# A change to a kernel

A Trainium2 kernel in raw Bass. Each change is traced through the code before it is run; then its result is given, and at the end why.

## The inputs

From the reference program:

~~~python
D_MODEL = 1024
BATCH = 1
SEQ = 1024
DEPTH = 1
DEC_BATCH = 8
DEC_SEQ = 1
PAST_LEN = 8192
PAGE_SIZE = 128
CHUNK = 128
A_WIDTH = D_MODEL
A_HEADS = 8
A_HEAD_DIM = A_WIDTH // A_HEADS
B_WIDTH = D_MODEL
B_GROUPS = 8
CONV_W = 3
FFN_HIDDEN = ((8 * D_MODEL // 3 + 255) // 256) * 256
EPS = 1e-6
IN_COLS = 2 * A_WIDTH + 3 * B_WIDTH + 2 * D_MODEL
SPLITS = (A_WIDTH, 2 * A_WIDTH, 2 * A_WIDTH + B_WIDTH, 2 * A_WIDTH + 2 * B_WIDTH,
          2 * A_WIDTH + 3 * B_WIDTH, 2 * A_WIDTH + 3 * B_WIDTH + D_MODEL)
kernel_name = "hybrid_sgu_shortconv_decoder_step"
_drawn_inputs = setup_inputs
def setup_inputs(seed: int = 0) -> dict:
    key = jax.random.key(seed)
    ks = jax.random.split(key, 24)
    f32 = jnp.float32
    nrm = lambda k, shape, s: (jax.random.normal(k, shape, f32) * s)
    gain = lambda k, shape: (1.0 + 0.05 * jax.random.normal(k, shape, f32))
    return {
        "x_prompt": nrm(ks[0], (BATCH, SEQ, D_MODEL), 1.0),
        "x_sample": nrm(ks[1], (DEC_BATCH, DEC_SEQ, D_MODEL), 1.0),
        "state_conv": nrm(ks[2], (DEPTH, DEC_BATCH, CONV_W - 1, B_WIDTH), 0.5),
        "mix_pre_g": gain(ks[3], (DEPTH, D_MODEL)),
        "mix_post_g": gain(ks[4], (DEPTH, D_MODEL)),
        "w_in": nrm(ks[5], (DEPTH, D_MODEL, IN_COLS), D_MODEL ** -0.5),
        "sgu_ln_g": gain(ks[6], (DEPTH, A_WIDTH)),
        "sgu_ln_b": nrm(ks[7], (DEPTH, A_WIDTH), 0.02),
        "w_s": nrm(ks[8], (DEPTH, A_HEADS, CHUNK, CHUNK), CHUNK ** -0.5),
        "b_s": 1.0 + nrm(ks[9], (DEPTH, A_HEADS, CHUNK), 0.1),
        "conv_w": nrm(ks[10], (DEPTH, CONV_W, B_WIDTH), CONV_W ** -0.5),
        "w_a_out": nrm(ks[11], (DEPTH, A_WIDTH, D_MODEL), A_WIDTH ** -0.5),
        "w_b_out": nrm(ks[12], (DEPTH, B_WIDTH, D_MODEL), B_WIDTH ** -0.5),
        "w_o": nrm(ks[13], (DEPTH, D_MODEL, D_MODEL), D_MODEL ** -0.5),
        "ffn_pre_g": gain(ks[14], (DEPTH, D_MODEL)),
        "ffn_post_g": gain(ks[15], (DEPTH, D_MODEL)),
        "w_gate": nrm(ks[16], (DEPTH, D_MODEL, FFN_HIDDEN), D_MODEL ** -0.5),
        "w_up": nrm(ks[17], (DEPTH, D_MODEL, FFN_HIDDEN), D_MODEL ** -0.5),
        "w_down": nrm(ks[18], (DEPTH, FFN_HIDDEN, D_MODEL), FFN_HIDDEN ** -0.5),
    }
def setup_inputs(seed=0):
    import zlib
    import numpy as np
    out = dict(_drawn_inputs(seed))
    spreads = {}
    factors = {'sgu_ln_b': 2.875}
    for name, (base, spread) in spreads.items():
        noise = np.random.default_rng([zlib.crc32(name.encode()), seed]).standard_normal(out[name].shape)
        drawn = base * np.exp(spread * noise) if base else spread * noise
        out[name] = __import__('jax').numpy.asarray(drawn.astype(out[name].dtype))
    for name, factor in factors.items():
        out[name] = (out[name] * factor).astype(out[name].dtype)
    return out
~~~

## The kernel

This version passes the check below. Parts that the changes do not touch are left out, as marked.

~~~python
from contextlib import ExitStack
import numpy as np
import concourse.bass as bass
from concourse import mybir
D = 1024
SEQ = 1024
NS = 8
KT = D // 128
FFN = 2816
EPS = 1e-6
SEED = float(0x5F3759DF - (1 << 22) - (1 << 30))
CS = 258
CP = 260
TOK = 4 * CS
MP = KT // 2
J = FFN // 256
COL_U, COL_V, COL_B, COL_C, COL_X, COL_RA, COL_RB = (i * D for i in range(7))
X, Y, Z, W = 0, 1, 2, 3
PBANK = [Z, W, Y, X, Z, Y, X]
PLAIN_BANK = [Z, W, Y, X]
# ... lines 21 to 34 left out
B_U, B_C, B_RA, B_RB, B_A, B_B, B_F = 0, 4, 16, 20, 24, 28, 32
# ... lines 36 to 38 left out
B_D = B_F + 2 * J
B_END = B_D + 3 * MP
# ... lines 41 to 44 left out
both, only = slice(0, 2), (slice(0, 1), slice(1, 2))
RUNS = [(b, both) for b in range(B_F)]
# ... lines 47 to 49 left out
R_LAST = len(RUNS) - 2
BASE, FIRST_RUN, LAST_RUN, SIDX = [0], {}, {}, []
for r, (b, _) in enumerate(RUNS):
    BASE.append(BASE[-1] + (4 if b in QORDER else 7))
    FIRST_RUN.setdefault(b, r)
    LAST_RUN[b] = r
    SIDX.append((SIDX[-1] if SIDX else 0) + (b not in QORDER))
# ... lines 57 to 66 left out
LOADS = [STAGE[:b + 1].count(STAGE[b]) for b in range(B_END)]
def done(run, i):
    return BASE[run] + i + 1
def used(b, pos):
    run = LAST_RUN[b]
    if b not in QORDER:
        return done(run, pos)
    return done(run, max(i for i, n in enumerate(QORDER[b]) if n // 2 == pos // 2))
def places(b):
    if b == B_UP0:
        return [3, 4, 5, 6]
    return [0, 1, 2, 3] if b in QORDER else list(range(7)) if b > B_UP0 else TURNED
def freed(b, pos):
    place = places(b)[pos]
    if b == B_F + 2:
        return used(B_UP0, place - 3) if place >= 3 else done(FIRST_RUN[B_F], 0)
    if b - 1 in QORDER and place >= 4:
        return BASE[FIRST_RUN[b - 1]]
# ... lines 85 to 90 stand in the diff
def ht_set(j):
    return (1, 0)[j] if j < 2 else j
def h_order(mp):
    return QORDER[B_B] if mp == 0 else (0, 3, 1, 2)
def slots_of(b):
    return SLOTS_A if b < B_B else SLOTS_M if b < B_F else SLOTS_B if b < B_D else SLOTS_D[(b - B_D) // MP]
def quarter_slot(b, q):
    return SLOT_A[q] if b < B_B else SLOT_M[q] if b < B_F else q + 4
# ... lines 99 to 110 left out
def build(nc, x_prompt, x_sample, state_conv, mix_pre_g, mix_post_g, w_in, sgu_ln_g, sgu_ln_b, w_s,
# ... lines 112 to 115 left out
    MUL, ADD, SUB = ALU.mult, ALU.add, ALU.subtract
    AX = mybir.AxisListType.X
# ... lines 118 to 125 left out
    with ctx:
        def sem(name):
            return ctx.enter_context(nc.semaphore(name))
# ... lines 129 to 165 left out
        s_a = at("s_a", sa_at, [128, 2, CS])
        s_bc = at("s_bc", sb_at, [128, 2, 2, CS])
        s_b, s_c = s_bc[:, 0], s_bc[:, 1]
# ... lines 169 to 196 left out
        ps = ctx.enter_context(nc.psum_tensor("ps", [128, 8, 512], f32))
        def reg(r, gs):
            return ps[:, 2 * r + gs.start:2 * r + gs.stop, 0:CS]
        def slot(s, part, gs=both, kp=slice(0, MP)):
            return tp[:, s, part, gs, kp, 0:CS]
        def slot_f(s, part, gs=both, kp=slice(0, MP)):
# ... lines 203 to 205 left out
        def slot_v(s, part, gs=both, kp=slice(0, MP)):
# ... lines 207 to 296 left out
        prod_done = sem("prod_done")
        s1_done, u1_done, u2_done, u3_done = sem("s1_done"), sem("u1_done"), sem("u2_done"), sem("u3_done")
        c11_done, c22_done, c12_done, c21_done = sem("c11_done"), sem("c22_done"), sem("c12_done"), sem("c21_done")
# ... lines 300 to 313 left out
        gate_in, h_ready = [sem(f"gate_in{n}") for n in range(4)], sem("h_ready")
        h_hi, h_lo = sem("h_hi"), sem("h_lo")
        o_in = [sem(f"o_in{m}") for m in range(KT)]
        o_hi, o_lo = sem("o_hi"), sem("o_lo")
        o_full, o_sq, o_scaled, o_packed = sem("o_full"), sem("o_sq"), sem("o_scaled"), sem("o_packed")
        post_in, pre2_in = sem("post_in"), sem("pre2_in")
        res_in, x1_saved = [sem("res_in0"), sem("res_in1")], sem("x1_saved")
        x1_done, x1_sq, x1n_ready, x1n_turned, x1n_kept = sem("x1_done"), sem("x1_sq"), sem("x1n_ready"), sem("x1n_turned"), sem("x1n_kept")
        f_hi, f_lo, ft_sum, ft_hi, ft_lo = sem("f_hi"), sem("f_lo"), sem("ft_sum"), sem("ft_hi"), sem("ft_lo")
# ... lines 323 to 329 stand in the diff
        y_out, y_packed, y_rooted, y_scaled, y_pool = sem("y_out"), sem("y_packed"), sem("y_rooted"), sem("y_scaled"), sem("y_pool")
        block = ctx.enter_context(nc.Block())
        def rows_of(t):
            return 128 if t < 8 else NS
        @block.tensor
        def _(pe):
            def three(outs, w_h, w_l, x_h, x_l, first, last):
                ins = None
                for n, (w, x) in enumerate(((w_h, x_h), (w_h, x_l), (w_l, x_h))):
                    for o, xc in zip(outs, x):
                        ins = pe.matmul(o, w, xc, start=first and n == 0, stop=last and n == 2)
# ... lines 341 to 368 left out
            def wv_products(i, x, w, k, first, last):
                for n in range(2):
                    ins = pe.matmul(ps[0:rows_of(V_TILES[i]), 2 * (i % 2) + n, :], x, w[:, k, 512 * n:512 * n + 512], start=first, stop=last)
# ... lines 372 to 443 left out
            def half(r, i, pair, ready=None):
# ... lines 445 to 447 left out
                for a in range(2):
                    pos = 2 * (n // 2) + a
                    pe.wait_ge(w_lo, lo_at(b, pos))
                    if ready:
                        pe.wait_ge(*ready(2 * a + n % 2))
# ... lines 453 to 458 left out
                ins.then_inc(prod_done, 1)
            def bank_free(r, pair):
                b = RUNS[r][0]
                if b in QORDER:
                    if b in BY_ACT:
                        pe.wait_ge(pl_act, PL_ACT[r] + PLAIN_BANK.index(pair) + 1)
                    else:
                        pe.wait_ge(pl_dve, PL_DVE[r] + PLAIN_BANK.index(pair) + 1)
                else:
                    pe.wait_ge({Z: u2_done, W: c22_done, Y: c12_done, X: c21_done}[pair], SIDX[r])
# ... lines 469 to 475 stand in the diff
                elif p == 6:
                    pe.wait_ge(u1_done, SIDX[r])
                elif RUNS[r - 1][0] != b:
                    bank_free(r - 1, PBANK[p])
                pair, s = PBANK[p], slots_of(b)[p]
                outs = [ps[:, 2 * pair + c, 0:CS] for c in range(gs.start, gs.stop)]
                w_h, w_l = w_ring(b, p)
                for kp in range(kps(b)):
                    ins = three(outs, w_h[:, kp], w_l[:, kp],
                                *([tp[:, s, part, n, kp, 0:CS] for n in range(gs.start, gs.stop)] for part in range(2)),
                                kp == 0, kp == kps(b) - 1)
                ins.then_inc(prod_done, 1)
            pe.wait_ge(smp_spread, 8)
            pe.wait_ge(v_gelu, 8)
            half(0, 0, Y)
            pe.wait_ge(v_gelu, 9)
            half(0, 1, X)
            pe.wait_ge(bias_ready, 1)
            pe.wait_ge(v_norm, 9)
            mix(0, Z)
            half(0, 2, W)
            pe.wait_ge(mix_out, 1)
            half(0, 3, Z)
            pe.wait_ge(pl_act, 2)
            mix(1, Y)
            mix(2, X)
            pe.wait_ge(pl_act, 4)
            half(1, 0, Z)
            pe.wait_ge(mix_out, 3)
            mix(3, X)
            half(1, 1, W)
            pe.wait_ge(mix_out, 2)
            half(1, 2, Y)
            pe.wait_ge(pl_act, 5)
            mix(4, Z)
            pe.wait_ge(mix_out, 4)
            half(1, 3, X)
            pe.wait_ge(pl_act, 6)
            mix(5, W)
            for r in (2, 3):
                for p in range(7):
# ... lines 517 to 521 left out
                    if r == 2 and p == 5:
                        pe.wait_ge(u2_done, 1)
                        mix(6, Z)
                        pe.wait_ge(c22_done, 1)
                        mix(7, W)
            for r in range(B_C, B_A):
                for p in range(7):
# ... lines 529 to 531 left out
                    if r == B_RA + 1 and p == 5:
                        pe.wait_ge(tail_ready, KT)
                        pe.wait_ge(c22_done, SIDX[r])
                        pe.transpose(ps[0:(2 + NS) * KT, 2 * W, 0:128], tail[:, :, :].rearrange("p j m -> p (j m)"), ident[:, :]) \
# ... lines 536 to 580 left out
            for j, k in enumerate(O_LOADS):
                for i, pair in ((0, Z), (1, Y)):
# ... lines 583 to 585 left out
            for i in range(2, 9):
                if i == 2:
                    bank_free(B_F - 1, X)
                    bank_free(B_F - 1, W)
                    pe.wait_ge(o_packed, 17)
                elif i == 3:
# ... lines 592 to 599 left out
            r = FIRST_RUN[B_F]
            for i in range(4):
                if i == 0:
                    pe.wait_ge(o_scaled, 7)
                elif i == 1:
# ... lines 605 to 618 left out
            for r in range(r + 4, R_LAST):
                b = RUNS[r][0]
                for p in range(7):
                    if b == B_F + 2 and p in (1, 3, 4, 6):
                        pe.wait_ge(ft_lo, (1, 3, 4, 6).index(p) + 1)
                    if b in (B_D, B_D + MP, B_D + 2 * MP):
                        pe.wait_ge(t_lo, 7 * ((b - B_D) // MP) + p + 1)
# ... lines 626 to 654 left out
            for p in range(7):
                product(R_LAST, p)
            for p in range(7):
                product(R_LAST + 1, p)
                if p == 3:
                    pe.wait_ge(c22_done, SIDX[R_LAST])
                    y_total(0)
            pe.wait_ge(c21_done, SIDX[R_LAST])
            for n, u in enumerate(Y_ORDER):
                if n == 4:
                    y_total(1)
                for v in (2 * n, 2 * n + 1):
                    if 3 <= v < 6:
                        pe.wait_ge((u2_done, c12_done, c21_done)[v - 3], SIDX[R_LAST + 1])
                    turn_y(v, u)
        @block.sync
        def _(sp):
# ... lines 672 to 681 left out
            def load(b):
                if b < B_C:
                    src = columns(w_in[0], COL_U + 256 * b)
                elif b < B_RA:
                    src = columns(w_in[0], (COL_C, COL_X, COL_B)[(b - B_C) % 3] + 256 * ((b - B_C) // 3))
                elif b < B_A:
                    src = columns(w_in[0], (COL_RA, COL_RB)[(b - B_RA) // MP] + 256 * (b % MP))
                elif b < B_F:
                    src = columns((w_a_out, w_b_out)[(b - B_A) // MP][0], 256 * (b % MP))
                elif b < B_D:
                    src = columns((w_gate, w_up)[(b - B_F) % 2][0], 256 * ((b - B_F) // 2))
                else:
                    src = columns(w_down[0], 256 * ((b - B_D) % MP), 2 * K_FIRST[(b - B_D) // MP], 2 * kps(b))
# ... lines 695 to 701 left out
                elif b == B_F + 3:
                    sp.wait_ge(x1n_ready, 9)
                    sp.wait_ge(x1_saved, 16 * 9)
                elif b >= 2:
# ... lines 706 to 760 left out
            def bt_load(t):
                sp.wait_ge(ht_saved[t], 16 * MP)
                sp.wait_ge(prod_done, done(B_B - 1, 3 + t))
                sp.dma_start(slot_f(SLOT_M[4 + t], 1), bt_dram[t]).then_inc(total_in[t], 16)
            def gate_load(b, parts=None):
                for i, n in enumerate(parts or (QORDER[b - 1] if b - 1 in QORDER else SPILL)):
                    if b == B_A:
                        sp.wait_ge(q_saved[n], 16 * 3 * MP)
                    elif b - 1 in QORDER:
# ... lines 770 to 788 left out
            for b in range(B_A, B_F):
                if b == B_A + 1:
                    sp.wait_ge(prod_done, BASE[B_A + 1])
# ... lines 792 to 794 left out
                if b == B_B - 1:
                    for i, n in enumerate((3, 0, 2)):
                        sp.wait_ge(prod_done, done(b, i))
# ... lines 798 to 800 left out
            def o_load(m):
                if m == 0:
                    sp.wait_ge(w_lo, HI_AT[B_F - 1])
                else:
                    sp.wait_ge(prod_done, done(B_F - 1, {2: 1, 1: 3, 3: 4, 4: 4, 5: 5, 6: 6, 7: 6}[m]))
# ... lines 806 to 850 left out
            def operand_load(n, src, counted, s, free):
                kp = kps(B_D + MP * n)
                sp.wait_ge(prod_done, free)
# ... lines 854 to 863 left out
            EARLY = (B_D - 5, B_D + 1, B_D + MP + 1)
            for b in range(B_F + 2, B_END):
                last = b + 1 in (B_D, B_D + MP, B_D + 2 * MP)
                if b + 2 < B_END:
                    load(b + 2)
                r, j, n = LAST_RUN[b], (b - B_F) // 2, (b + 1 - B_D) // MP
                spills = b < B_D and (b - B_F) % 2
                if last:
                    total_load(n, 1, done(r, 0))
                    row_load(n, 2, done(r, 1))
                if spills:
                    spill_hidden(j, 0)
                if last:
                    total_load(n, 3, done(r, 2))
                    total_load(n, 4, done(r, 3))
                if spills:
                    spill_hidden(j, 1)
                if last:
                    row_load(n, 5, done(r, 4))
                if spills:
                    spill_hidden(j, 2)
                if last:
                    total_load(n, 6, done(r, 5))
# ... lines 887 to 896 left out
                if b in EARLY:
                    n = EARLY.index(b)
                    row_load(n, 0, BASE[LAST_RUN[(B_UP0, B_D - 1, B_D + MP - 1)[n]] + 1])
# ... lines 900 to 906 left out
            def y_store(v):
# ... lines 908 to 914 left out
                else:
                    b, gg, cols = y_tile(u)
                    first = 256 * (2 * gg + b) + cols.start
                    dst, rows = y_prompt[0, first:first + 128, columns], 128
                sp.dma_start(dst, y_rows[u][0:rows, columns]).then_inc(y_out, 16)
            sp.wait_ge(prod_done, BASE[FIRST_RUN[B_D + 2 * MP]])
# ... lines 921 to 926 left out
            sp.wait_ge(prod_done, done(R_LAST, 2))
            x1_load(6)
            x1_load(7)
            sp.wait_ge(prod_done, done(R_LAST, 5))
# ... lines 931 to 938 left out
        def _(pool):
# ... lines 940 to 945 left out
            for part, (smp, ready) in enumerate(((smp_hi, xn_hi_done), (smp_lo, xn_lo_done))):
                pool.wait_ge(ready, 1)
# ... lines 948 to 977 left out
            for part, ready in enumerate((h_hi, h_lo)):
                pool.wait_ge(ready, 16)
# ... lines 980 to 985 left out
            def sum_square(e):
                if e not in FIRST_SQUARES:
# ... lines 988 to 993 left out
                    pool.tensor_tensor(total, total, ysq(n % 2)[:, gs], ADD).then_inc(y_added, 1)
            for b in range(B_F + 2, B_END):
                if b > B_D + 2 * MP:
                    e = 4 * (b - 1 - B_D - 2 * MP)
# ... lines 998 to 1019 left out
            for v in range(0, 18, 3):
# ... lines 1021 to 1027 left out
                pool.tensor_tensor(y, y, y_tmp[v // 3 % 2][0:rows, :], ADD).then_inc(y_pool, 1)
# ... lines 1029 to 1049 left out
        def _(act):
# ... lines 1051 to 1068 left out
            def hi(b, p):
# ... lines 1070 to 1073 left out
                elif b in QORDER or p in (0, 2, 6):
# ... lines 1075 to 1083 left out
                elif b and b != B_F:
                    act.wait_ge(prod_done, freed(b, p))
                act.activation(w_ring(b, p, kp)[0], src, ACT.Copy).then_inc(w_hi, 1)
            def prepare(b, first=0, last=7):
                for p in range(first, min(last, 4 if b in QORDER else 7)):
                    hi(b, p)
            def s1(r):
                gs = RUNS[r][1]
                act.wait_ge(prod_done, done(r, 0))
                if SIDX[r] > 1:
                    act.wait_ge(c21_done, SIDX[r] - 1)
                act.activation(s_a[:, gs], reg(Z, gs), ACT.Copy).then_inc(s1_done, 1)
# ... lines 1096 to 1125 left out
            def u_plain(r, i, bank):
                act.wait_ge(prod_done, done(r, i))
                if 4 * r + i >= 2:
                    act.wait_ge(u_prod, 4 * r + i - 1)
                act.activation(q[:, i % 2], reg(bank, both), ACT.Gelu_apprx_tanh).then_inc(pl_act, 1)
            def u_gelu(n, ready, r):
                act.wait_ge(ready, SIDX[r])
                act.activation(q[:, n], q[:, n], ACT.Gelu_apprx_tanh).then_inc(u_act, 1)
            act.wait_ge(vs_out, 16)
            u_plain(0, 0, Y)
            u_plain(0, 1, X)
            prepare(1, 0, 2)
            u_plain(0, 2, W)
            tx_split(0)
            u_plain(0, 3, Z)
            prepare(1, 2)
            tx_split(1)
            u_plain(1, 0, Z)
            prepare(2, 0, 1)
            tx_split(2)
            u_plain(1, 1, W)
            prepare(2, 1, 3)
            u_plain(1, 2, Y)
            prepare(2, 3, 5)
            tx_split(3)
            u_plain(1, 3, X)
            prepare(2, 5)
            for r in range(2, B_C):
                s1(r)
                prepare(r + 1, 0, 2)
                u_gelu(0, c11_done, r)
                prepare(r + 1, 2, 4)
                u_gelu(1, c22_done, r)
                prepare(r + 1, 4, 5)
                u_gelu(0, c12_done, r)
                prepare(r + 1, 5)
                u_gelu(1, c21_done, r)
# ... lines 1163 to 1165 left out
            def a_split(n):
# ... lines 1167 to 1169 left out
                else:
                    act.wait_ge(prod_done, done(B_A - 1, {0: 0, 2: 2, 3: 5}[n]))
# ... lines 1172 to 1174 left out
            def gate(n, ready, r):
                act.wait_ge(ready, SIDX[r])
# ... lines 1177 to 1182 left out
            for r in range(B_RA, B_A):
# ... lines 1184 to 1192 left out
                gate(0, c11_done, r)
# ... lines 1194 to 1200 left out
                gate(3, c22_done, r)
                if not last:
                    prepare(r + 1, 5, 6)
                if r == B_RA + 1:
                    act.wait_ge(tail_turned, 1)
                    act.wait_ge(b_ready, 4 * MP)
                    act.activation(tail_out[:, :], ps[0:(2 + NS) * KT, 2 * W, 0:128], ACT.Copy).then_inc(tail_copied, 1)
# ... lines 1208 to 1212 left out
                gate(1, c12_done, r)
# ... lines 1214 to 1218 left out
                gate(2, c21_done, r)
# ... lines 1220 to 1243 left out
            def h_split(mp, i):
                n = h_order(mp)[i]
                act.wait_ge(h_ready, 4 * mp + i + 1)
                act.wait_ge(prod_done, done(B_F - 1, mp - 1) if mp else done(B_B, 1))
# ... lines 1248 to 1304 left out
            def x1n_keep(i):
                t = O_TILES[i]
                act.wait_ge(x1n_turned, i + 1)
                first, second = x1n_banks(i)
                if t == 8:
                    rows = bank_pair(first, NS).rearrange("p k (g b i) -> p b g k i", g=2, b=2)
# ... lines 1311 to 1313 left out
                else:
                    b, gg, off = home(t)
                    dst = g[:, :, b, gg, off:off + 128]
                    if second == first + 1:
                        ins = act.activation(dst, bank_pair(first), ACT.Copy)
                    else:
                        for n, bank in enumerate((first, second)):
# ... lines 1321 to 1329 left out
            def silu_plain(r, i):
                n, gs = QORDER[B_F][i], RUNS[r][1]
                act.wait_ge(prod_done, done(r, i))
                act.activation(q[:, n, gs], reg(PLAIN_BANK[i], gs), ACT.Silu).then_inc(pl_act, 1)
# ... lines 1334 to 1364 left out
            r = FIRST_RUN[B_F]
# ... lines 1366 to 1389 left out
            def silu(n, ready, r):
                act.wait_ge(ready, SIDX[r])
                act.activation(q[:, n], q[:, n], ACT.Silu).then_inc(silu_ready, 1)
            def t_split(n, p):
                s, ks = SLOTS_D[n][p], slice(0, kps(B_D + MP * n))
# ... lines 1395 to 1410 left out
            for j in range(1, J):
                b = B_F + 2 * j
                r = FIRST_RUN[b]
# ... lines 1414 to 1417 left out
                silu(0, c11_done, r)
                prepare(b + 1, 2, 5)
                silu(3, c22_done, r)
                prepare(b + 1, 5, 6)
                silu(1, c12_done, r)
                prepare(b + 1, 6)
                silu(2, c21_done, r)
                if j < J - 1:
                    s1(r + 1)
                    prepare(b + 2)
                else:
                    t_begin(0, r + 1, b + 2)
            def sq_gain(e):
                m, b, gs = y_event(e)
# ... lines 1432 to 1438 stand in the diff
                    dst = ysq(n % 2)
                    if n >= 2:
                        act.wait_ge(y_added, n - 1)
                act.activation(dst[:, gs], g[:, m, b, gs], ACT.Square).then_inc(y_sq, 1)
                if e != 18:
                    gain(e)
            def gain(e):
                m, b, gs = y_event(e)
                act.activation(g[:, m, b, gs], g[:, m, b, gs], ACT.Copy, scale=par[:, P_OUT + m:P_OUT + m + 1]).then_inc(y_gained, 1)
            for b in range(B_D, B_END - 1):
                r, (kb, mp) = FIRST_RUN[b], divmod(b - B_D, MP)
# ... lines 1450 to 1482 left out
            s1(R_LAST)
# ... lines 1484 to 1486 left out
            s1(R_LAST + 1)
# ... lines 1488 to 1500 left out
        def _(dve):
# ... lines 1502 to 1506 left out
            def rsqrt(y, less_half, t):
                link(dve.tensor_scalar(y.bitcast(i32), less_half.bitcast(i32), -0.5, SEED, MUL, ADD))
                for _ in range(3):
                    newton(y, less_half, t)
            def newton(y, less_half, t):
                link(dve.tensor_scalar(t, y, y, less_half, MUL, MUL))
                link(dve.tensor_scalar(y, t, 1.5, y, ADD, MUL))
            def row_root(i):
# ... lines 1515 to 1517 left out
                link(dve.tensor_scalar(a, small[0:rows, i:i + 1], -0.5 / D, -0.5 * EPS, MUL, ADD))
# ... lines 1519 to 1538 left out
            def v_layer_norm(i):
# ... lines 1540 to 1546 left out
                link(dve.tensor_scalar(a, small[0:rows, 37:38], EPS, -0.5, ADD, MUL))
# ... lines 1548 to 1561 left out
            for i in range(9):
# ... lines 1563 to 1568 left out
                if i == 0:
# ... lines 1570 to 1572 left out
                    dve.tensor_tensor(v_smp[0:NS, :], v_smp[0:NS, :], ln_b[0:NS, :], ADD).then_inc(vs_ready, 1)
                if i == 7:
# ... lines 1575 to 1580 left out
                    dve.tensor_tensor(mix_s[:, :, :], mix_s[:, :, :], mix_b[:, :, 0:1].to_broadcast((128, KT, NS)), ADD).then_inc(const_copied, 1)
            def tx_total(n):
                x_q0, x_q1, x_q2, x_q3, t1, t2, t3, t4 = SLOT_A
                q1, q3 = slot_f(t3, 1), slot_f(t3, 0)
                if n == 0:
                    dve.tensor_tensor(q1, slot_v(x_q1, 0), slot_v(x_q1, 1), ADD)
                    link(dve.tensor_tensor(q3, slot_v(x_q3, 0), slot_v(x_q3, 1), ADD))
                    link(dve.tensor_tensor(slot_f(t1, 1), q1, slot_v(x_q0, 0), SUB))
                    ins = dve.tensor_tensor(slot_f(t1, 1), slot_f(t1, 1), slot_v(x_q0, 1), SUB)
                elif n == 1:
                    dve.wait_ge(tx_sum, 1)
                    ins = dve.tensor_tensor(slot_f(t2, 1), q3, slot_f(t1, 1), SUB)
                elif n == 2:
                    ins = dve.tensor_tensor(slot_f(t3, 1), q3, q1, SUB)
                else:
                    dve.wait_ge(tx_sum, 2)
                    link(dve.tensor_tensor(slot_f(t4, 1), slot_v(x_q2, 0), slot_f(t2, 1), SUB))
                    ins = dve.tensor_tensor(slot_f(t4, 1), slot_f(t4, 1), slot_v(x_q2, 1), ADD)
# ... lines 1599 to 1603 left out
            def sums(b, i):
# ... lines 1605 to 1607 left out
                dve.wait_ge(prod_done, freed(b, p))
# ... lines 1609 to 1611 left out
                if i == 0:
                    ins = dve.tensor_tensor(out, a21, a22, ADD)
                elif i == 1:
                    dve.wait_ge(s_sum, SUM_BASE[b] + 1)
                    ins = dve.tensor_tensor(out, ring(ring_f, b, 1, kp), a11, SUB)
                elif i == 2:
# ... lines 1618 to 1622 left out
            def c11(r, dst):
                gs = RUNS[r][1]
                dve.wait_ge(prod_done, done(r, 2))
                dve.wait_ge(s1_done, SIDX[r])
                dve.tensor_tensor(dst, reg(Y, gs), s_a[:, gs], ADD).then_inc(c11_done, 1)
            def u1(r):
                gs = RUNS[r][1]
                dve.wait_ge(prod_done, done(r, 3))
                dve.wait_ge(c11_done, SIDX[r])
                dve.tensor_tensor(s_a[:, gs], reg(X, gs), s_a[:, gs], ADD).then_inc(u1_done, 1)
            def u3(r, dst):
                gs = RUNS[r][1]
                dve.wait_ge(u1_done, SIDX[r])
                dve.tensor_tensor(dst, reg(W, gs), s_a[:, gs], ADD).then_inc(u3_done, 1)
            def u2(r):
                gs = RUNS[r][1]
                dve.wait_ge(prod_done, done(r, 4))
                dve.wait_ge(u3_done, SIDX[r])
                dve.tensor_tensor(s_a[:, gs], reg(Z, gs), s_a[:, gs], ADD).then_inc(u2_done, 1)
            def c22(r, dst):
                gs = RUNS[r][1]
                dve.wait_ge(u2_done, SIDX[r])
                dve.tensor_tensor(dst, reg(W, gs), s_a[:, gs], ADD).then_inc(c22_done, 1)
            def c12(r, dst):
                gs = RUNS[r][1]
                dve.wait_ge(u3_done, SIDX[r])
                dve.wait_ge(prod_done, done(r, 5))
                dve.tensor_tensor(dst, reg(Y, gs), dst, ADD).then_inc(c12_done, 1)
            def c21(r, dst):
                gs = RUNS[r][1]
                dve.wait_ge(prod_done, done(r, 6))
                dve.tensor_tensor(dst, reg(X, gs), s_a[:, gs], ADD).then_inc(c21_done, 1)
            def mix_evict(m, r):
                heads = gv[:, :, 128 * m:128 * m + 128]
                dve.wait_ge(mixed, m + 1)
                dve.scalar_tensor_tensor(heads, bank_pair(2 * r), par[:, P_LN + m:P_LN + m + 1],
                                         mix_b[:, m:m + 1, :].to_broadcast((128, 8, 128)), MUL, ADD).then_inc(mix_out, 1)
# ... lines 1660 to 1675 left out
            dve.tensor_tensor(mix_b[:, :, :], mix_b[:, :, :], bank_pair(4), ADD).then_inc(bias_ready, 1)
            tx_total(0)
            dve.wait_ge(bias_ready, 1)
            mix_evict(0, Z)
# ... lines 1680 to 1683 left out
            mix_evict(1, Y)
            mix_evict(2, X)
# ... lines 1686 to 1688 left out
            mix_evict(3, X)
# ... lines 1690 to 1694 left out
            mix_evict(4, Z)
# ... lines 1696 to 1699 left out
            mix_evict(5, W)
# ... lines 1701 to 1703 left out
            for r in range(2, B_C):
# ... lines 1705 to 1707 left out
                c11(r, q[:, 0])
# ... lines 1709 to 1712 left out
                u3(r, q[:, 0])
                sums(r + 1, 1)
                u2(r)
                c22(r, q[:, 1])
# ... lines 1717 to 1719 left out
                c12(r, q[:, 0])
                sums(r + 1, 3)
                if r == 2:
                    mix_evict(6, Z)
                    mix_evict(7, W)
# ... lines 1725 to 1727 left out
                c21(r, q[:, 1])
                dve.wait_ge(u_act, at_r + 4)
                u_product(2 * r + 1, 0, q[:, 1])
            def middle(r, nb, dst):
                u1(r)
                u3(r, dst)
                sums(nb, 1)
                u2(r)
            def c_run(r, mp):
# ... lines 1737 to 1742 left out
                c11(r, q[:, 0])
                middle(r, r + 1, q[:, 1])
                c22(r, q[:, 3])
                sums(r + 1, 2)
                c12(r, q[:, 1])
                sums(r + 1, 3)
                c21(r, q[:, 2])
# ... lines 1750 to 1754 left out
            def conv(mp, a, taps):
# ... lines 1756 to 1762 left out
                for k in taps:
                    tap = par[:, P_CONV + KT * k + m:P_CONV + KT * k + m + 1]
                    rows = c_in[:, a, k:k + SEQ].rearrange("p (g b t) -> p g b t", g=2, b=2)
                    if k:
                        dve.wait_ge(conv_step, 3 * m + k)
                        for gg in range(2):
                            dve.scalar_tensor_tensor(out_s[:, gg], smp[k][:, gg], tap, out_s[:, gg], MUL, ADD)
                            ins = dve.scalar_tensor_tensor(out[:, gg], rows[:, gg], tap, out[:, gg], MUL, ADD)
# ... lines 1771 to 1775 left out
            def x_run(r, mp):
# ... lines 1777 to 1780 left out
                c11(r, s_b[:, :])
                dve.wait_ge(c11_done, SIDX[r])
                cx_product(2 * mp, 0, 0, s_b, 0).then_inc(cx_done, 1)
                middle(r, r + 1, s_c[:, :])
                dve.wait_ge(cx_done, 4 * mp + 1)
                c22(r, s_b[:, :])
                sums(r + 1, 2)
                dve.wait_ge(c22_done, SIDX[r])
                cx_product(2 * mp + 1, 1, 1, s_b, 3).then_inc(cx_done, 1)
                c12(r, s_c[:, :])
                sums(r + 1, 3)
                dve.wait_ge(c12_done, SIDX[r])
                cx_product(2 * mp, 0, 1, s_c, 1).then_inc(cx_done, 1)
                conv(mp, 0, (0,))
                c21(r, s_b[:, :])
                dve.wait_ge(c21_done, SIDX[r])
                cx_product(2 * mp + 1, 1, 0, s_b, 2).then_inc(cx_done, 1)
            def b_run(r, mp):
                conv(mp, 0, (1, 2))
                sums(r + 1, 0)
                c11(r, s_b[:, :])
                dve.wait_ge(conv_step, 6 * mp + 3)
                dve.wait_ge(c11_done, SIDX[r])
                dve.tensor_tensor(q[:, 0], s_b[:, :], q[:, 0], MUL).then_inc(b_ready, 1)
                u1(r)
                u3(r, s_c[:, :])
# ... lines 1807 to 1812 left out
                c22(r, s_b[:, :])
                sums(r + 1, 2)
                dve.wait_ge(c22_done, SIDX[r])
                dve.tensor_tensor(q[:, 3], s_b[:, :], q[:, 3], MUL).then_inc(b_ready, 1)
                c12(r, s_c[:, :])
                sums(r + 1, 3)
                dve.wait_ge(c12_done, SIDX[r])
                dve.tensor_tensor(q[:, 1], s_c[:, :], q[:, 1], MUL).then_inc(b_ready, 1)
                dve.wait_ge(b_ready, 4 * mp + 2)
                c21(r, s_b[:, :])
                dve.wait_ge(c21_done, SIDX[r])
                dve.tensor_tensor(q[:, 2], s_b[:, :], q[:, 2], MUL).then_inc(b_ready, 1)
# ... lines 1825 to 1850 left out
            def at_total(n):
                dve.wait_ge(prod_done, done(B_A - 1, (1, 3, 4, 6)[n]))
# ... lines 1853 to 1864 left out
            for n, r in enumerate(range(B_RA, B_A)):
# ... lines 1866 to 1874 left out
                c11(r, q[:, 0])
# ... lines 1876 to 1878 left out
                u3(r, q[:, 1])
# ... lines 1880 to 1885 left out
                c22(r, q[:, 3])
                sums(r + 1, 2)
                c12(r, q[:, 1])
                sums(r + 1, 3)
                c21(r, q[:, 2])
            def a_plain(i):
                n = QORDER[B_A][i]
                dve.wait_ge(prod_done, done(B_A, i))
# ... lines 1894 to 1896 left out
                dve.tensor_tensor(g[:, n // 2, n % 2], reg(PLAIN_BANK[i], both), q[:, n], MUL).then_inc(pl_dve, 1)
            def a_gate(r, n, src, ready):
                mp = r - B_A
                dve.wait_ge(ready, SIDX[r])
# ... lines 1901 to 1926 left out
            for r in range(B_A + 1, B_B):
# ... lines 1928 to 1932 left out
                c11(r, s_b[:, :])
                a_gate(r, 0, s_b[:, :], c11_done)
                u1(r)
                u3(r, s_c[:, :])
# ... lines 1937 to 1941 left out
                c22(r, s_b[:, :])
                sums(r + 1, 2)
                a_gate(r, 3, s_b[:, :], c22_done)
                c12(r, s_c[:, :])
                sums(r + 1, 3)
                a_gate(r, 1, s_c[:, :], c12_done)
# ... lines 1948 to 1950 left out
                c21(r, s_b[:, :])
                a_gate(r, 2, s_b[:, :], c21_done)
                if r == B_A + 1:
                    b_rest(0)
                elif last:
# ... lines 1956 to 1962 left out
            for i, n in enumerate(QORDER[B_B]):
                part, tmp = g[:, n // 2, n % 2], (s_b, s_c)[i % 2]
                dve.wait_ge(prod_done, done(B_B, i))
# ... lines 1966 to 1968 left out
                dve.tensor_tensor(tmp, reg(PLAIN_BANK[i], both), q[:, n], MUL).then_inc(pl_dve, 1)
                dve.wait_ge(pl_dve, PL_DVE[B_B] + i + 1)
                dve.tensor_tensor(part, part, tmp, ADD).then_inc(h_ready, 1)
                sums(B_B + 1, i)
                bt_rest(i)
            def b_gate(r, i, src, ready):
                mp, n = r - B_B, (0, 3, 1, 2)[i]
                part = g[:, 2 * mp + n // 2, n % 2]
                dve.wait_ge(ready, SIDX[r])
# ... lines 1978 to 1980 left out
                dve.tensor_tensor(part, part, src, ADD).then_inc(h_ready, 1)
            for mp, r in enumerate(range(B_B + 1, B_F), 1):
# ... lines 1983 to 1988 left out
                c11(r, s_b[:, :])
                b_gate(r, 0, s_b[:, :], c11_done)
                u1(r)
                u3(r, s_c[:, :])
# ... lines 1993 to 1996 left out
                elif last:
# ... lines 1998 to 2001 left out
                c22(r, s_b[:, :])
                sums(r + 1, 2)
                b_gate(r, 1, s_b[:, :], c22_done)
# ... lines 2005 to 2007 left out
                c12(r, s_c[:, :])
                sums(r + 1, 3)
                b_gate(r, 2, s_c[:, :], c12_done)
# ... lines 2011 to 2014 left out
                c21(r, s_b[:, :])
                b_gate(r, 3, s_b[:, :], c21_done)
            for step in range(12, 16):
                h_rest(step)
            def o_root(i, col, ready):
# ... lines 2020 to 2022 left out
                dve.wait_ge(ready, 2 * i + 1)
                dve.tensor_scalar(a, small[0:rows, col:col + 1], -0.5 / D, -0.5 * EPS, MUL, ADD)
                dve.wait_ge(ready, 2 * i + 2)
# ... lines 2026 to 2028 left out
            def x1(i):
# ... lines 2030 to 2038 left out
                dve.tensor_tensor(sums, sums, on_rows[0:rows], ADD).then_inc(x1_done, 1)
# ... lines 2040 to 2055 left out
            def o_fold(i):
# ... lines 2057 to 2061 left out
                dve.tensor_tensor(whole, whole, low, ADD).then_inc(o_packed, 1)
            for i in range(9):
# ... lines 2064 to 2066 left out
                elif i == 5:
# ... lines 2068 to 2071 left out
            def up_plain(r, i):
                n, gs = QORDER[B_UP0][i], RUNS[r][1]
                dve.wait_ge(prod_done, done(r, i))
                dve.wait_ge(pl_act, PL_ACT[r - 1] + i + 1)
                dve.tensor_tensor(q[:, n, gs], reg(PLAIN_BANK[i], gs), q[:, n, gs], MUL).then_inc(pl_dve, 1)
            def ft_total(n):
# ... lines 2078 to 2080 left out
                elif n == 1:
                    dve.wait_ge(ft_sum, 1)
                    ins = dve.tensor_tensor(slot_f(1, 1), x1n_both(1, 1), slot_f(0, 1), SUB)
                elif n == 2:
                    dve.wait_ge(prod_done, done(LAST_RUN[B_F], 3))
# ... lines 2086 to 2093 left out
            r = FIRST_RUN[B_F]
# ... lines 2095 to 2116 left out
            def t_rest(n, p):
                s, ks = SLOTS_D[n][p], slice(0, kps(B_D + MP * n))
# ... lines 2119 to 2128 left out
            for j in range(1, J):
                b = B_F + 2 * j
                r = FIRST_RUN[b]
# ... lines 2132 to 2137 left out
                c11(r, q[:, 0])
                middle(r, b + 1, q[:, 1])
                c22(r, q[:, 3])
                sums(b + 1, 2)
                c12(r, q[:, 1])
                sums(b + 1, 3)
                c21(r, q[:, 2])
# ... lines 2145 to 2148 left out
                def hidden(n, i, ready):
                    dve.wait_ge(silu_ready, 4 * (j - 1) + 1 + i)
                    dve.wait_ge(ready, SIDX[r + 1])
# ... lines 2152 to 2161 left out
                c11(r + 1, hq[:, 0])
                hidden(0, 0, c11_done)
# ... lines 2164 to 2166 left out
                u3(r + 1, hq[:, 1])
# ... lines 2168 to 2171 left out
                c22(r + 1, hq[:, 3])
                sums(b + 2, 2)
                hidden(3, 1, c22_done)
                if last:
                    t_rest(0, 2)
                c12(r + 1, hq[:, 1])
                sums(b + 2, 3)
                hidden(1, 2, c12_done)
                if last:
                    t_rest(0, 3)
                c21(r + 1, hq[:, 2])
                dve.wait_ge(hid_ready, 4 * (j - 1) + 3)
                hidden_total(j, 0, hq)
                hidden(2, 3, c21_done)
                if last:
                    t_rest(0, 4)
                hidden_total(j, 2, hq)
# ... lines 2189 to 2214 stand in the diff
                if n is not None:
                    t_rest(n, 1)
# ... lines 2217 to 2239 stand in the diff
                dve.wait_ge(y_root, n + 1)
                dve.tensor_scalar(base, total, -0.5 / D, -0.5 * EPS, MUL, ADD)
                link(dve.reciprocal(inv_y, sq))
                link(dve.tensor_tensor(tmp, inv_y, inv_y, MUL))
                link(dve.tensor_tensor(tmp, tmp, base, MUL))
                dve.scalar_tensor_tensor(inv_y, tmp, 1.5, inv_y, ADD, MUL).then_inc(y_rooted, 1)
                dve.wait_ge(y_rooted, n + 1)
            def y_unit(v):
# ... lines 2248 to 2252 left out
                dve.scalar_tensor_tensor(y, ps[0:rows, y_bank(v), :], y_scale_of(u), y, MUL, ADD).then_inc(y_done, 1)
            for b in range(B_D, B_D + MP):
                r, m, mp = FIRST_RUN[b], 2 * (b - B_D), b - B_D
# ... lines 2256 to 2261 left out
                elif mp == 1:
                    for n in range(4):
                        dve.wait_ge(ht_saved[n], 16 * (MP + J))
                c11(r, g[:, m, 0])
# ... lines 2266 to 2270 left out
                u3(r, g[:, m, 1])
# ... lines 2272 to 2279 left out
                c22(r, g[:, m + 1, 1])
                sums(b + 1, 2)
                if mp == MP - 1:
                    t_rest(1, 2)
                c12(r, g[:, m, 1])
                sums(b + 1, 3)
                if mp == MP - 1:
                    t_rest(1, 3)
                if mp == 0:
# ... lines 2289 to 2300 stand in the diff
                if v % 3:
                    y_unit(v)
_INS = ["x_prompt", "x_sample", "state_conv", "mix_pre_g", "mix_post_g", "w_in", "sgu_ln_g", "sgu_ln_b", "w_s", "b_s",
        "conv_w", "w_a_out", "w_b_out", "w_o", "ffn_pre_g", "ffn_post_g", "w_gate", "w_up", "w_down"]
_OUTS = [("y_prompt", (1, SEQ, D)), ("y_sample", (NS, 1, D)), ("conv_prompt", (1, 1, 2, D)),
         ("conv_sample", (1, NS, 2, D)), ("v_sample", (1, NS, 1, D))]
def kernel(**inputs):
    import concourse.bacc as bacc
    from concourse.bass_utils import run_bass_kernel_spmd as run
# ... lines 2310 to 2318 left out
    r = run(nc, [arrays], core_ids=[0])
    return tuple(r.results[0]["out_" + name] for name, _ in _OUTS)
~~~

## The check

Each version is built for the chip and then run in the instruction-level simulator with its race detector on. The run must end, and the outputs must be finite and agree with the reference within bounds. A version can fail by a data race, a semaphore race, a deadlock, NaN or inf, wrong values, a read of memory that it has not written, or a refusal by the build. The simulator fills memory that was never written with NaN and refuses most reads of bytes that still belong to an earlier tile. The race detector takes semaphore waits and drains, with what follows from them, as order. Queue order serves between TensorE's matmuls and transposes, except in the row-tile case below; on another engine it does not order a compute instruction's write after an earlier compute instruction's read, whatever the distance. It also counts as data races, when nothing orders them, two engines on one PSUM bank and 32-partition quadrant, reads included; two matmuls from different row tiles of one tiling mode into one bank and quadrant; and two Pool instructions in which different Q7 cores both read or both write the same 16 partitions, the cores being counted from each operand's start partition. A wait on an engine's compute instruction covers its earlier compute instructions. Most reads of SBUF or PSUM bytes last written under another tensor's name are refused, padding included.

## Change 1, to the kernel above

~~~diff
--- before.py
+++ after.py
@@ -85,6 +85,8 @@
     return used(b - 1, places(b - 1).index(place))
 def lo_at(b, pos):
     return HI_AT[b] + 1 + (pos if b in QORDER else LO_ORDER.index(pos))
+def parts_of(r):
+    return 4 * (r - FIRST_RUN[B_D + MP])
 def kps(b):
     n = max(b - B_D, 0) // MP
     return K_FIRST[n + 1] - K_FIRST[n] if b >= B_D else MP
@@ -323,7 +325,7 @@
         silu_ready, hid_ready = sem("silu_ready"), sem("hid_ready")
         hid_saved = [sem(f"hid_saved{n}") for n in range(4)]
         first_in, ht_ready, ht_saved = sem("first_in"), sem("ht_ready"), [sem(f"ht_saved{t}") for t in range(4)]
-        d_tmp, d_acc = sem("d_tmp"), sem("d_acc")
+        d_part = sem("d_part")
         y_sq, y_gained, y_added, y_sum, y_root = sem("y_sq"), sem("y_gained"), sem("y_added"), sem("y_sum"), sem("y_root")
         pre_first = sem("pre_first")
         x1_in, y_turned, y_done = [sem("x1_in0"), sem("x1_in1"), sem("x1_in2")], sem("y_turned"), sem("y_done")
@@ -469,7 +471,9 @@
             def product(r, p):
                 b, gs = RUNS[r]
                 pe.wait_ge(w_lo, lo_at(b, p))
-                if p == 4:
+                if p == 4 and b >= B_D + MP:
+                    pe.wait_ge(d_part, parts_of(r) + 1)
+                elif p == 4:
                     pe.wait_ge(s1_done, SIDX[r])
                 elif p == 5:
                     pe.wait_ge(c11_done, SIDX[r])
@@ -1432,7 +1436,8 @@
                 n = squares_before(e)
                 if e < 4:
                     act.wait_ge(hid_ready, 4 * (J - 1))
-                act.wait_ge(d_acc, e + 1)
+                run = FIRST_RUN[B_D + 2 * MP + e // 4] if e < 12 else R_LAST + (e - 12) // 4
+                act.wait_ge((c11_done, c22_done, c12_done, c21_done)[e % 4], SIDX[run])
                 if e in FIRST_SQUARES:
                     dst = ysum(b)
                 else:
@@ -2189,26 +2194,29 @@
                 hidden_total(j, 1, hq)
                 dve.wait_ge(hid_ready, 4 * j)
                 hidden_total(j, 3, hq)
-            def gather(m, b, src, gs, ready):
-                dve.tensor_tensor(g[:, m, b, gs], g[:, m, b, gs], src[:, gs], ADD).then_inc(ready, 1)
-            def down_rest(r, ready, count, n=None, first=None):
+            def down_rest(r, n=None, first=None):
                 b, gs = RUNS[r]
-                m = 2 * ((b - B_D) % MP)
+                m, parts = 2 * ((b - B_D) % MP), parts_of(r)
                 nb = b + 1 if r < R_LAST else None
+                c_11, c_12, c_21, c_22 = (g[:, m + a, c, gs] for a, c in ((0, 0), (0, 1), (1, 0), (1, 1)))
                 if first is not None:
                     t_rest(first, 4)
+                dve.wait_ge(s1_done, SIDX[r])
+                dve.tensor_tensor(c_11, reg(Z, gs), c_11, ADD).then_inc(d_part, 1)
                 sums(nb, 0)
                 if n is not None:
                     t_rest(n, 0)
-                if count:
-                    dve.wait_ge(ready, count)
-                c11(r, s_b[:, gs])
-                dve.wait_ge(c11_done, SIDX[r])
-                gather(m, 0, s_b, gs, ready)
+                dve.wait_ge(prod_done, done(r, 1))
+                dve.tensor_tensor(c_12, reg(W, gs), c_12, ADD).then_inc(d_part, 1)
+                dve.wait_ge(prod_done, done(r, 2))
+                dve.wait_ge(d_part, parts + 1)
+                dve.tensor_tensor(c_11, reg(Y, gs), c_11, ADD).then_inc(c11_done, 1)
                 if first is not None:
                     t_rest(first, 5)
                 u1(r)
-                u3(r, s_c[:, gs])
+                dve.wait_ge(d_part, parts + 2)
+                dve.wait_ge(u1_done, SIDX[r])
+                dve.tensor_tensor(c_12, c_12, s_a[:, gs], ADD).then_inc(u3_done, 1)
                 sums(nb, 1)
                 if first is not None:
                     t_rest(first, 6)
@@ -2217,23 +2225,23 @@
                 if r > R_LAST:
                     y_root_of(0)
                 u2(r)
-                dve.wait_ge(ready, count + 1)
-                c22(r, s_b[:, gs])
+                dve.wait_ge(u2_done, SIDX[r])
+                dve.tensor_tensor(c_22, c_22, s_a[:, gs], ADD).then_inc(d_part, 1)
                 sums(nb, 2)
-                dve.wait_ge(c22_done, SIDX[r])
-                gather(m + 1, 1, s_b, gs, ready)
+                dve.wait_ge(d_part, parts + 3)
+                dve.tensor_tensor(c_22, reg(W, gs), c_22, ADD).then_inc(c22_done, 1)
                 if n is not None:
                     t_rest(n, 2)
-                c12(r, s_c[:, gs])
+                dve.tensor_tensor(c_21, c_21, s_a[:, gs], ADD).then_inc(d_part, 1)
+                dve.wait_ge(prod_done, done(r, 5))
+                dve.wait_ge(u3_done, SIDX[r])
+                dve.tensor_tensor(c_12, reg(Y, gs), c_12, ADD).then_inc(c12_done, 1)
                 sums(nb, 3)
-                dve.wait_ge(c12_done, SIDX[r])
-                gather(m, 1, s_c, gs, ready)
                 if n is not None:
                     t_rest(n, 3)
-                dve.wait_ge(ready, count + 2)
-                c21(r, s_b[:, gs])
-                dve.wait_ge(c21_done, SIDX[r])
-                gather(m + 1, 0, s_b, gs, ready)
+                dve.wait_ge(prod_done, done(r, 6))
+                dve.wait_ge(d_part, parts + 4)
+                dve.tensor_tensor(c_21, reg(X, gs), c_21, ADD).then_inc(c21_done, 1)
             def y_root_of(n):
                 base, sq, inv_y, tmp = y_small(n)
                 total = ps[:, 6 + n, 0:4 + n]
@@ -2289,12 +2297,11 @@
                     dve.wait_ge(hid_saved[2], 16 * J)
                 c21(r, g[:, m + 1, 0])
             for i in range(MP):
-                down_rest(FIRST_RUN[B_D + MP + i], d_tmp, 4 * i, 2 if i == MP - 1 else None, None if i else 1)
-            dve.wait_ge(d_tmp, 4 * MP)
+                down_rest(FIRST_RUN[B_D + MP + i], 2 if i == MP - 1 else None, None if i else 1)
             for i in range(MP - 1):
-                down_rest(FIRST_RUN[B_D + 2 * MP + i], d_acc, 4 * i, None, None if i else 2)
-            down_rest(R_LAST, d_acc, 12)
-            down_rest(R_LAST + 1, d_acc, 16)
+                down_rest(FIRST_RUN[B_D + 2 * MP + i], None, None if i else 2)
+            down_rest(R_LAST)
+            down_rest(R_LAST + 1)
             for v in range(18):
                 if v == 8:
                     y_root_of(1)
~~~

### Trace

1. The hunks, in order.
- `parts_of(r) = 4 * (r - FIRST_RUN[B_D + MP])`: new base count for `d_part`.
- `d_tmp` and `d_acc` go, `d_part` comes.
- `product`: at `p == 4` with `b >= B_D + MP`, TensorE waits for `d_part >= parts_of(r) + 1` in place of `s1_done`. Pair `PBANK[4] = Z`, banks 4 and 5.
- `sq_gain`: ScalarE waits on `c11_done`, `c22_done`, `c12_done`, `c21_done` at `SIDX[run]` in place of `d_acc`.
- `down_rest`, first half: `gather`, `s_b`, `s_c` go; VectorE adds Z, W (banks 6, 7) and Y (banks 2, 3) straight into `g`.
- `down_rest`, second half: `c_22`, `c_12`, `c_21` accumulate in `g` from `s_a`, W, Y and X (banks 0, 1).
- Callers: new arguments; `dve.wait_ge(d_tmp, 4 * MP)` goes.

2. Numbers. `MP = 4`, `J = 11`, `B_D = 32 + 22 = 54`, `B_END = 66`. `down_rest` serves blocks 58 to 64, then `R_LAST` and `R_LAST + 1`, which are run numbers 7 and 8 after `FIRST_RUN[58]` if blocks 58 to 64 have one run each. Lines 47 to 49, which build these runs, are left out; the old counts 0, 4, 8, 12, 16 on `d_acc` show consecutive calls. Each call increments `d_part` four times: after the Z add, the first W add, `c_22 + s_a`, `c_21 + s_a`. So `parts_of` gives 0, 4, ..., 28, 32, which equals the count before each call. All increments come from VectorE alone.

3. Values. With P0 to P6 written to Z, W, Y, X, Z, Y, X: old c11 = P2 + P0; `s_a` = P0 + P3 after `u1`; c12 = P1 + P0 + P3 + P5; `s_a` = P0 + P3 + P4 after `u2`; c22 = P1 + that; c21 = P6 + that. New: `c_11` gains Z (P0) then Y (P2). `c_12` gains W (P1), `s_a` after `u1`, Y (P5). `c_22` gains `s_a` after `u2`, then W. `c_21` gains `s_a`, then X (P6). The indices `(m,0), (m,1), (m+1,0), (m+1,1)` match the old `gather` targets. Only the fp32 addition order differs.

4. Operands. Each new add has at most one PSUM input, and the shapes are `[128, gs, 258]` on both sides. `c_12 + s_a` has two SBUF inputs, both from partition 0. `g` is written by the first group's `c11(r, g[:, m, 0])`, `u3`, `c22`, `c21` before any read here.

5. The new read of Z. Do ScalarE and VectorE meet on banks 4 and 5? `s1` reads `reg(Z, gs)` and increments `s1_done`; the new add follows `dve.wait_ge(s1_done, SIDX[r])`. `s1` itself waits for `done(r, 0)`, so P0 is complete too. Does P4 overwrite Z early? It waits for `d_part >= parts + 1`, the increment of that very add, which came after `s1_done`. Both readers are covered. P0 of the next run waits through `bank_free` on `u2_done`, and `u2` follows the Z add on VectorE. For `R_LAST + 1` with `b` unchanged no `bank_free` runs, but `gs` selects one bank of each pair; which run takes which slice stands in the lines left out.

6. W. The first read waits for `done(r, 1)`. The last read increments `c22_done`, which `bank_free` for W and `pe.wait_ge(c22_done, SIDX[R_LAST])` before `y_total(0)` wait on. `y_total(0)` feeds `ps[:, 6, 0:4]`; run `R_LAST + 1` then reads the bank that its `gs` names, and `y_root_of(0)` reads on the same engine. `y_total(1)` comes after `turn_y` waits for `u2_done`, `c12_done`, `c21_done` at `SIDX[R_LAST + 1]`, and the `c22_done` add precedes the `c12_done` add, so bank 7 is released.

7. Y and X. The Y add waits for `done(r, 2)` and increments `c11_done`, awaited by P5. `u1` is unchanged and P6 waits for `u1_done`. The P5 read waits for `done(r, 5)` and the P6 read for `done(r, 6)`; they raise `c12_done` and `c21_done` once each, as `bank_free` expects.

8. Same-engine order on `g`. The Trainium skill, VectorE: DVE Perf Modes, warns that a read after a write on VectorE needs a semaphore. `c_11`: second add after `d_part >= parts + 1`. `c_12`: second add after `parts + 2`, third after `u3_done`. `c_22`: second after `parts + 3`. `c_21`: second after `parts + 4`. Each pair has its wait.

9. Order on `s_a`. `s1(r)` writes it after `c21_done >= SIDX[r] - 1`; the last read, `c_21 + s_a`, precedes the `c21_done` add, and a wait covers earlier instructions. `u1` reads it: `c11` no longer supplies the `s1_done` wait, but the wait at the head of `down_rest` does. `u2` overwrites it after `u3_done`, raised by the add that reads it. `c_12 + s_a` waits for `u1_done`; `c_22 + s_a` and `c_21 + s_a` both follow `dve.wait_ge(u2_done, SIDX[r])`.

10. Among the removed waits: `ready >= count`, `count + 1`, `count + 2`, and `d_tmp >= 16`. The first three guarded `s_b` and `s_c`, unused here now. Is `g` ordered from one group to the next? Block 58 touches `g[:, 0:2]`, last written in block 54; block 62 rewrites what block 58 wrote. The head wait on `s1_done` at `SIDX[r]` follows ScalarE's wait on `c21_done >= SIDX[r] - 1`, the last VectorE add of the run before, so every earlier write to `g` is covered. For `R_LAST + 1` the same chain holds.

11. `sq_gain`. The old `d_acc` order per run was `(m,0), (m+1,1), (m,1), (m+1,0)`, that is c11, c22, c12, c21, matching the tuple at `e % 4`. `e = 0` gives block 62, `e = 11` block 64, `e = 12` to 15 `R_LAST`, `e = 16` to 19 `R_LAST + 1`. Each semaphore now marks the final add to that part of `g`, so the `Square` and `gain` come after VectorE's last access.

12. Deadlock? The head of `down_rest` now waits for `s1_done` before `sums(nb, 0)` and `t_rest(n, 0)`. `s1(r)` needs P0 and the previous `c21_done`. In the printed ScalarE code `s1(r + 1)` precedes `prepare(b + 2)`, but that is ahead of the down loop. The ScalarE order inside the down loop, lines 1450 to 1482, is left out. P4 needs only the first add; the wait for `done(r, 1)` is weaker than the old one for `done(r, 2)` at that place. The `sq_gain` waits are met at nearly the same places in VectorE's stream as the old ones. No cycle appears.

13. Forecast. Counts, values and bank hand-overs close on printed lines, except where these are left out, as for the run list. The riskiest new access is VectorE's read of `reg(Z, gs)`, closed against ScalarE by `dve.wait_ge(s1_done, SIDX[r])` and against P4 by `pe.wait_ge(d_part, parts_of(r) + 1)`. The version should pass.

Verdict before the run: it passes the check (chance of passing: 88 in 100).

### Result

The version passed the check. It also gave the right result on a Trainium2 chip.

## Why change 1 passed

A near version failed with a data race:

~~~text
PsumBankConflict: PSUM bank conflict (core 0): Activation READ(ps) and the earlier DVE READ(ps) both use PSUM bank 4, partitions 0-31, and nothing orders them: the earlier instruction is DVE instruction #1336 and engine Activation is only synchronized with DVE instructions through #1334.
Prior Instruction I-21222 : DVE TensorTensor wait:S[prod_done]>=397 out=[dt.float32@g_62_set:[[8256, 128], [1, 516]]] in=[dt.float32@ps_set+2048:[[4096, 128], [512, 2], [1, 258]], dt.float32@g_62_set:[[8256, 128], [1, 516]]] op=AluOpType.add  update:S[d_part]++1
[cut]
~~~

From that version to this one:

~~~diff
--- before.py
+++ after.py
@@ -472,8 +472,8 @@
                 b, gs = RUNS[r]
                 pe.wait_ge(w_lo, lo_at(b, p))
-                if p == 4:
+                if p == 4 and b >= B_D + MP:
+                    pe.wait_ge(d_part, parts_of(r) + 1)
+                elif p == 4:
                     pe.wait_ge(s1_done, SIDX[r])
-                    if b >= B_D + MP:
-                        pe.wait_ge(d_part, parts_of(r) + 1)
                 elif p == 5:
                     pe.wait_ge(c11_done, SIDX[r])
@@ -2202,5 +2202,5 @@
                 if first is not None:
                     t_rest(first, 4)
-                dve.wait_ge(prod_done, done(r, 0))
+                dve.wait_ge(s1_done, SIDX[r])
                 dve.tensor_tensor(c_11, reg(Z, gs), c_11, ADD).then_inc(d_part, 1)
                 sums(nb, 0)
@@ -2214,5 +2214,4 @@
                 if first is not None:
                     t_rest(first, 5)
-                dve.wait_ge(s1_done, SIDX[r])
                 u1(r)
                 dve.wait_ge(d_part, parts + 2)
~~~

The weakest place is the new VectorE read of `reg(Z, gs)` at the head of `down_rest`. ScalarE's `s1` reads the same pair, banks 4 and 5, once `done(r, 0)` is met. The rule comes from the Trainium skill, PSUM — Partial Sum Buffer: two engines on one bank and quadrant collide, reads against reads included. The check counts this as a data race, and the message agrees.

`dve.wait_ge(s1_done, SIDX[r])` before the add puts it after ScalarE's read and, through that, after product 0 is complete.

The near version waited there only on `prod_done` at `done(r, 0)` and kept the `s1_done` wait further down, before `u1(r)`. Both engines then waited on the same increment, and neither waited for the other's read. The message shows I-21222 waiting on `prod_done` alone, reading `ps_set+2048`, which is 4 × 512 and so bank 4, and updating `d_part`. It names an Activation read of that bank, likely the copy in `s1`.

With the wait moved up, `d_part >= parts_of(r) + 1` follows both readers, so TensorE needs no `s1_done` wait at `p == 4`. The version also gave the right result on the chip; the near version on a chip is not run.

The trace in hindsight. Step 5 decided it: it asked whether ScalarE and VectorE meet on banks 4 and 5 and closed this with `dve.wait_ge(s1_done, SIDX[r])`, the wait that the near version lacked at that place. Recounted: `B_D = 32 + 22 = 54`, `B_END = 66`, four `d_part` increments per call, `parts_of` from 0 to 32 over nine calls. Left-out lines carried the run list in step 2, the `gs` slices and `y_total` in steps 5 and 6, and ScalarE's order in the down loop in steps 10 and 12. The pass settles these for the simulator: no deadlock, no bank conflict in the last two runs.

To carry over. When a change gives a PSUM bank a second reader on another engine, check that the new read waits on the first reader's semaphore, since a shared wait on the matmul's completion leaves the two reads unordered. Then check that the next matmul into that bank follows both readers.
